# A change to a kernel

A Trainium2 kernel in raw Bass. Each change is traced through the code before it is run; then its result is given, and at the end why.

## The inputs

From the reference program:

~~~python
D_MODEL = 1024
BATCH = 1
SEQ = 128
DEPTH = 2
DEC_BATCH = 1
DEC_SEQ = 512
PAST_LEN = 128
GRID_W = 64
N_HEADS = 8
HEAD_DIM = 64
W_ATT = N_HEADS * HEAD_DIM
NA_ROWS = 8
NA_COLS = 16
NA_SPAN = 2 * NA_COLS
ROPE_BASE = 10000.0
Q_BLOCK = 128
W_CONV = 512
CONV_K = 31
W_POOL = 512
POOL_WINDOWS = (2, 4, 8, 16)
POOL_GROUP = W_POOL // len(POOL_WINDOWS)
W_SGU = 512
SGU_GROUPS = 4
SGU_GROUP_W = W_SGU // SGU_GROUPS
SGU_CHUNK = 128
N_BRANCH = 4
BRANCH_W = 512
N_EXPERTS = 16
EC_CAPACITY = 2
D_EXPERT = 1024
EPS = 1e-6
NEG_INF = -1e30
IN_SIZES = (W_ATT, W_ATT, W_ATT, 2 * W_CONV, W_POOL, W_SGU, W_SGU, N_BRANCH * D_MODEL)
D_IN = sum(IN_SIZES)
IN_SPLITS = tuple(int(s) for s in np.cumsum(IN_SIZES)[:-1])
kernel_name = "hybrid_diffusion_parallel_mixer_step"
_drawn_inputs = setup_inputs
def setup_inputs(seed: int = 0) -> dict:
    key = jax.random.key(seed)
    ks = iter(jax.random.split(key, 40))
    nrm = lambda shape, s: jax.random.normal(next(ks), shape, jnp.float32) * s
    D = D_MODEL
    return {
        'x_prompt': nrm((BATCH, SEQ, D), 1.0),
        'x_sample': nrm((DEC_BATCH, DEC_SEQ, D), 1.0),
        'cache_k': nrm((DEC_BATCH, DEPTH, N_HEADS, PAST_LEN, HEAD_DIM), 1.0),
        'cache_v': nrm((DEC_BATCH, DEPTH, N_HEADS, PAST_LEN, HEAD_DIM), 1.0),
        'c': nrm((DEC_BATCH, D), 1.0),
        'c_ctx': nrm((D,), 1.0),
        'w_ada': nrm((DEPTH, D, 6 * D), 0.5 * D ** -0.5),
        'b_ada': nrm((DEPTH, 6 * D), 0.02),
        'norm1_g': 1.0 + nrm((DEPTH, D), 0.02),
        'w_in': nrm((DEPTH, D, D_IN), D ** -0.5),
        'rpb': nrm((DEPTH, N_HEADS, 2 * NA_ROWS - 1, 2 * NA_COLS - 1), 0.1),
        'conv_w': nrm((DEPTH, CONV_K, W_CONV), CONV_K ** -0.5),
        'conv_b': nrm((DEPTH, W_CONV), 0.02),
        'conv_ln_g': 1.0 + nrm((DEPTH, W_CONV), 0.02),
        'conv_ln_b': nrm((DEPTH, W_CONV), 0.02),
        'pool_w': nrm((DEPTH, len(POOL_WINDOWS), POOL_GROUP, POOL_GROUP), POOL_GROUP ** -0.5),
        'pool_scale': 1.0 + nrm((DEPTH, W_POOL), 0.02),
        'sgu_ln_g': 1.0 + nrm((DEPTH, W_SGU), 0.02),
        'sgu_ln_b': nrm((DEPTH, W_SGU), 0.02),
        'sgu_w': nrm((DEPTH, SGU_GROUPS, SGU_CHUNK, SGU_CHUNK), SGU_CHUNK ** -0.5),
        'sgu_b': 1.0 + nrm((DEPTH, SGU_GROUPS, SGU_CHUNK), 0.02),
        'w_branch': nrm((DEPTH, N_BRANCH, BRANCH_W, D), BRANCH_W ** -0.5),
        'w_out': nrm((DEPTH, D, D), D ** -0.5),
        'norm2_g': 1.0 + nrm((DEPTH, D), 0.02),
        'w_router': nrm((DEPTH, D, N_EXPERTS), D ** -0.5),
        'w1': nrm((DEPTH, N_EXPERTS, D, D_EXPERT), D ** -0.5),
        'w3': nrm((DEPTH, N_EXPERTS, D, D_EXPERT), D ** -0.5),
        'w2': nrm((DEPTH, N_EXPERTS, D_EXPERT, D), D_EXPERT ** -0.5),
        'final_g': 1.0 + nrm((D,), 0.02),
    }
def setup_inputs(seed=0):
    import zlib
    import numpy as np
    out = dict(_drawn_inputs(seed))
    spreads = {}
    factors = {'cache_k': 3.915,
     'cache_v': 3.288,
     'norm1_g': 2.902,
     'rpb': 8.0,
     'conv_b': 7.116,
     'conv_ln_g': 8.0,
     'conv_ln_b': 21.395,
     'pool_scale': 8.0,
     'sgu_ln_g': 8.0,
     'sgu_ln_b': 8.0,
     'sgu_b': 8.0,
     'norm2_g': 6.863,
     'final_g': 7.448}
    for name, (base, spread) in spreads.items():
        noise = np.random.default_rng([zlib.crc32(name.encode()), seed]).standard_normal(out[name].shape)
        drawn = base * np.exp(spread * noise) if base else spread * noise
        out[name] = __import__('jax').numpy.asarray(drawn.astype(out[name].dtype))
    for name, factor in factors.items():
        out[name] = (out[name] * factor).astype(out[name].dtype)
    return out
~~~

## The kernel

This version passes the check below. Parts that the changes do not touch are left out, as marked.

~~~python
from contextlib import ExitStack
import numpy as np
import concourse.bass as bass
# ... lines 4 to 9 stand in the diff
P = 128
LAYERS = 2
D = 1024
KC = D // P
LAT, CTX = 512, 128
TOK = LAT + CTX
HALF = TOK // 2
TT = TOK // P
HEADS, HD = 8, 64
# ... lines 19 to 21 left out
BC = BW // P
# ... lines 23 to 27 left out
PLEN = PPAD + LAT + PPAD + CTX + PPAD
PCTX = PPAD + LAT + PPAD
NE = 16
CAPL, CAPC = 2 * LAT // NE, 2 * CTX // NE
CAP = CAPL + CAPC
HALVES = 2 * NE
# ... lines 34 to 44 left out
ADA_BLOCKS = 12
ADA_EARLY = (4, 4)
# ... lines 47 to 57 left out
HK = KC // 2
# ... lines 59 to 68 left out
EXP_BLOCKS = 6
FIRST_BLOCKS, LOOP_BLOCKS, LAST_BLOCKS = 4, 3 * (HALVES - 2), 2
STAGES = 4
SLOT_OF, FILL_OF, MIX_AT, EXP_AT, BLOCK_AT = [], [], [], [], [{}, {}]
# ... lines 73 to 103 left out
def staged_before(l, n):
# ... lines 105 to 111 stand in the diff
SQ_AT, ADD_AT, NORM_AT = {}, {}, {}
# ... lines 113 to 125 stand in the diff
    v_turned=5, v_tok=5, prob_pad=1, bias_built=24,
    s_done=20, s_ready=40, p_exp=40, p_norm=40, p_turned=40, pt_ready=40, o_done=20, o_ready=8,
    h_sum=4, h_third=1, sum_ready=104, gate_step=182, gate_copy=104, gate_sum=104, gate_sig=32, br_done=8, br_terms=12, br_sums=48, br_step=84, br_copy=48, br_sum=48, br_read=32, br_used=24, out_done=8, ctx_out_done=2, x_mixed=8, xc_mixed=2, ctx_squared=2, ctx_norm_sum=1, ctx_var=1, ctx_root=1, xc_norm=1, hc_act=4, hc_pool=4,
# ... lines 129 to 135 stand in the diff
        out[name] = at
        at += n
    return out, at
PAR, NPAR = _layout([("b_ada", 48), ("g1", KC), ("g2", KC), ("conv_b", BC), ("conv_g", BC),
# ... lines 140 to 148 left out
def step_kernel(nc, a):
    with ExitStack() as ctx:
        def sb(name, n):
            return ctx.enter_context(nc.sbuf_tensor(name, [P, n], F32))
        def sem(name):
            return ctx.enter_context(nc.semaphore(name))
        ring = sb("ring", SLOTS * 4096)
        region_x = sb("region_x", KC * TOK)
        hT = sb("hT", KC * TOK)
        region_m = sb("region_m", KC * TOK)
        region_b = sb("region_b", 3 * BC * TOK + BC * 656)
        region_r = sb("region_r", 7168)
# ... lines 161 to 163 left out
        sig = sb("sig", 2 * TOK)
        rstd = sb("rstd", 656)
# ... lines 166 to 169 left out
        PS = [ctx.enter_context(nc.psum_tensor(f"ps{i}", [P, 2, 512], F32)) for i in range(4)]
# ... lines 171 to 176 left out
        ones, ident, perm = con("ones", P), con("ident", P), con("perm", P)
        cosT, sinT = con("cos", LAT), con("sin", LAT)
        mod3 = mod[:, :].rearrange("p (c g) -> p c g", g=2)
        msc = mscale[:, :].rearrange("p (n k g) -> p n k g", n=2, g=2)
        sq2 = sq[:, :].rearrange("p (b t) -> p b t", b=2)
# ... lines 182 to 192 left out
        mod_next = sig[:, 0:96].rearrange("p (c g) -> p c g", g=2)
        ada_part = small[:, 80:112].rearrange("p (m g c) -> p m g c", m=4, g=4)
        zp = region_r[:, 0:4 * PLEN].rearrange("p (c t) -> p c t", c=BC)
        zp_flat = region_r[:, 0:4 * PLEN]
# ... lines 197 to 213 left out
        BK = BC // 2
# ... lines 215 to 244 left out
        ctx_sq = sig[:, 128:128 + KC * CTX].rearrange("p (k t) -> p k t", k=KC)
        nmax, rsum, rinv = small[:, 0:2], small[:, 2:4], small[:, 4:6]
        stats6 = small[:, 8:38].rearrange("p (t s) -> p t s", t=TT)
        stats2 = small[:, 38:48].rearrange("p (t s) -> p t s", t=TT)
# ... lines 249 to 258 stand in the diff
        HC = 4 * CAP
# ... lines 260 to 266 stand in the diff
        best_at = region_r[0:NE, 1408:1408 + CAP]
# ... lines 268 to 278 stand in the diff
        stage_in = [sem(f"stage_in{i}") for i in range(STAGES)]
        x_in = [sem("x_in0"), sem("x_in1")]
# ... lines 281 to 290 stand in the diff
            pool_d poolw_done pool_ready sgu_norm sgu_mixed sgu_ready turned roped
            v_turned v_tok prob_pad bias_built
            s_done s_ready p_exp p_norm p_turned pt_ready o_done o_ready
            h_sum h_third sum_ready gate_step gate_copy gate_sum gate_sig br_done br_terms br_sums br_step br_copy br_sum br_read br_used out_done ctx_out_done x_mixed xc_mixed ctx_squared ctx_norm_sum ctx_var ctx_root xc_norm hc_act hc_pool
# ... lines 295 to 301 stand in the diff
            n = {}
            def inc(ins, name=own, by=1):
                n[name] = n.get(name, 0) + by
                ins.then_inc(S[name], by)
                return n[name]
            def link(ins, name=own):
                eng.wait_ge(S[name], inc(ins, name))
            return link, inc
        def needs(eng, l):
            def need(name, n):
                eng.wait_ge(S[name], l * PER_LAYER[name] + n)
            return need
        @block.sync
        def _(sp):
# ... lines 316 to 324 left out
            for l in range(LAYERS):
# ... lines 326 to 338 left out
                for n, (name, p) in enumerate(MIX_ORDER[l]):
# ... lines 340 to 346 left out
                    if (l, n) == (0, 0):
                        sp.dma_start(first_block, a["w_conv0"]).then_inc(first_in, 16)
# ... lines 349 to 353 left out
                for n in range(SLOTS):
                    load(EXP_AT[l] + n, expert_block(n))
                need("h2_turned", TT)
                load_stage(SLOTS + 2)
# ... lines 358 to 369 stand in the diff
            sp.wait_ge(stored, 16 * KC)
            sp.wait_ge(kv_stored, 2 * 16 * LAYERS)
        @block.tensor
        def _(pe):
            pending = []
            def mm(*args, **kw):
                ins = pe.matmul(*args, **kw)
                if pending:
                    ins.then_inc(slot_used[pending.pop(0)], 1)
# ... lines 379 to 385 left out
            def columns(split):
                return ((0, 0, HALF), (1, HALF, TOK)) if split == "half" else ((0, 0, LAT), (1, LAT, TOK))
# ... lines 388 to 391 left out
            def norm_sum(key):
                if key[0] == "mix":
                    pe.wait_ge(S["square_used"], ADD_AT[key] + KC - 1)
                    mm(PS[2][:, 0, :], ones, rstd[:, 0:LAT], start=True, stop=True).then_inc(S["norm_sum"], 1)
                    return
                if key[1] == 0:
# ... lines 398 to 412 stand in the diff
                if k >= ACT_CHUNKS and where == "in":
                    pe.wait_ge(S["hc_ready"], (KC - ACT_CHUNKS) * l + k - ACT_CHUNKS + 1)
            def layer(l):
                need = needs(pe, l)
# ... lines 417 to 922 left out
                next_ada(("turn", 1), ("rows", 2), ("turn", 2), ("rows", 3), ("turn", 3))
# ... lines 924 to 931 stand in the diff
                        ins.then_inc(slot_used[pending.pop(0)], 1)
                    return ins
                def turn_rows(g, b=0):
                    if type(g) is int and g < 2:
                        pe.wait_ge(rows_in[0], l * (8 * NE) + 16)
                    else:
                        need("rows_split", g - 1)
                    for k in range(4):
# ... lines 940 to 952 stand in the diff
                        for k in range(KC):
                            for at in range(0, P, WCOLS):
                                z = (m, k, at) == (3, KC - 1, P - WCOLS)
                                ins = (pe.matmul if z else mm)(
# ... lines 957 to 959 left out
                    ins.then_inc(S[done], 1)
                    read(EXP_AT[l] + n)
                def expert_half(i, n, turns, second):
# ... lines 963 to 966 left out
                    if type(i) is not int or i:
                        need("xs_parked", i)
                    turn_rows(i + 2)
                    if type(i) is not int or i:
# ... lines 971 to 977 stand in the diff
                turn_rows(1, 1)
                expert_half(0, 0, 0, False)
# ... lines 980 to 1017 stand in the diff
        @block.scalar
        def _(sc):
# ... lines 1020 to 1022 left out
# ... lines 1023 to 1034 stand in the diff
                sc.activation(ap, ap, ACT.Sqrt).then_inc(S["root_ready"], 1)
            def modulate(l, norm, chunks=range(KC)):
                at = KC * NORM_AT["mix" if norm else "in", l]
                for k in chunks:
# ... lines 1039 to 1043 left out
                    sc.activation(h[:, k, 0:LAT], h[:, k, 0:LAT], ACT.Identity, scale=msc[:, norm, k, 0:1],
                                  bias=mod3[:, 24 * norm + k, 0:1]).then_inc(S["h_ready"], 1)
# ... lines 1046 to 1054 left out
            def layer(l):
# ... lines 1056 to 1073 left out
                def proj_in(q, between=None):
                    a_bank, c_bank, _, d_bank = proj_banks(q)
# ... lines 1076 to 1086 left out
                if l == 0:
# ... lines 1088 to 1093 left out
                    for n in range(4):
# ... lines 1095 to 1098 left out
                        if n == 1:
                            sc.dma_start(params[:, PAR_FIRST:], a["params"][0][:, PAR_FIRST:]).then_inc(S["params_in"], 16)
                            sc.dma_start(consts[:, CON_FIRST:], a["consts"][:, CON_FIRST:]).then_inc(consts_in, 16)
                else:
# ... lines 1103 to 1111 stand in the diff
                    ps = tile_of(name, 2 * (c % 2))
                    if c >= 2:
                        need("conv_in", 2 * (c - 1))
                    for b, t0, t1 in ((0, 0, LAT), (1, LAT, TOK)):
                        sc.activation(sig2[:, c % 2, t0:t1], ps[:, b, 0:t1 - t0], ACT.Sigmoid).then_inc(S["conv_sig"], 1)
                    ada_ps = PS[TILES.index(("ada", 4 + c // 2)) % 3]
                    if c in (1, 2):
# ... lines 1119 to 1125 stand in the diff
                        g, out = 2 * q + m, proj_tile(q, m)
                        sc.activation(zp[:, g, PPAD:PPAD + LAT], out[:, 0:LAT], ACT.Copy).then_inc(S["pool_in"], 1)
                        sc.activation(zp[:, g, PCTX:PCTX + CTX], out[:, LAT:TOK], ACT.Copy).then_inc(S["pool_in"], 1)
# ... lines 1129 to 1155 left out
                def conv_silu(c):
                    need("conv_norm", 2 + c + 1)
                    for t0, at, n in ((0, 0, LAT), (LAT, CCTX, CTX)):
                        last = sc.activation(br_conv[:, c, t0:t0 + n], br_conv[:, c, at:at + n], ACT.Silu,
                                             scale=par("conv_g", BC)[:, c:c + 1],
                                             bias=par("conv_beta", BC)[:, c:c + 1])
                    last.then_inc(S["conv_ready"], 1)
                def pool_out(g):
                    need("poolw_done", g + 1)
                    for b, t0, t1 in ((0, 0, LAT), (1, LAT, TOK)):
                        sc.activation(br_pool[:, g, t0:t1], PS[3][:, b, 0:t1 - t0], ACT.Copy,
                                      scale=par("pool_scale", BC)[:, g:g + 1]).then_inc(S["pool_ready"], 1)
# ... lines 1168 to 1314 left out
                def affinities_in(part):
                    need("aff_turned", part)
                    b, t0, t1 = ((0, 0, LAT), (1, LAT, TOK))[part - 1]
# ... lines 1318 to 1354 left out
                if l + 1 < LAYERS:
                    sc.dma_start(params[:, :], a["params"][l + 1]).then_inc(S["params_in"], 16)
                h_rows_out(2)
                next_ada(("turn", 0))
                exp_affinities(2)
                next_ada(("rows", 1))
                h_rows_out(3)
# ... lines 1362 to 1387 stand in the diff
                        sc.wait_ge(stage_in[at], 16 * (staged_before(l, n) + 1))
# ... lines 1389 to 1400 stand in the diff
        @block.vector
        def _(v):
            link, inc = linker(v, "dve_step")
            def add_square(key, k, n):
                v.wait_ge(S["squared"], SQ_AT[key] + k + 1)
                link(v.tensor_tensor(rstd[:, 0:n], rstd[:, 0:n], sq2[:, k % 2, 0:n], ALU.add), "square_used")
            def inverse_root(key, roots):
                v.wait_ge(S["norm_sum"], NORM_AT[key] + 1)
# ... lines 1409 to 1427 left out
            def modulation(l, norm, g, raw):
                n0, n1 = (0, 4 * ADA_EARLY[l]) if norm == 0 else (4 * ADA_EARLY[l], 48)
                v.wait_ge(S["mod_sum"], ADA_BLOCKS * l + n1 // 4)
                link(v.tensor_tensor(mod3[:, n0:n1, :], raw[:, n0:n1, :],
                                     par("b_ada", 48)[:, n0:n1].unsqueeze(2).broadcast_to([P, n1 - n0, 2]), ALU.add))
                link(v.scalar_tensor_tensor(msc[:, norm], mod3[:, 24 * norm + 8:24 * norm + 16, :], 1.0,
                                            par(g, KC).unsqueeze(2).broadcast_to([P, KC, 2]), ALU.add, ALU.mult),
                     "mod_ready")
            def layer(l):
# ... lines 1437 to 1449 left out
                def sum_tiles(q, step):
                    a_bank, c_bank, b_bank, _ = proj_banks(q)
# ... lines 1452 to 1733 left out
                def top(c, c0, t0, t1, cap):
# ... lines 1735 to 1748 left out
                for c in range(CAPL, CAP, 8):
                    top(c, CAPL, LAT, TOK, CAPC)
# ... lines 1751 to 1767 stand in the diff
                        return
                    at, slot = (n - SLOTS) % STAGES, SLOT_OF[EXP_AT[l] + n]
                    v.wait_ge(stage_in[at], 16 * (staged_before(l, n) + 1))
                    v.wait_ge(slot_used[slot], FILL_OF[EXP_AT[l] + n] + 1)
                    v.tensor_copy(ring[:, slot * 4096:(slot + 1) * 4096], stage[at]).then_inc(slot_loaded[slot], 16)
                v.sem_inc(S["y_copied"], 1)
                for g in range(2):
                    need("rows_turned", g + 1)
                    v.tensor_copy(flat(xs)[:, g * HC:(g + 1) * HC], PS[2][:, g, 0:HC]).then_inc(S["xs_ready"], 1)
                for i in range(HALVES):
                    e, half = divmod(i, 2)
                    need("rows_turned", i + 3)
# ... lines 1780 to 1788 stand in the diff
                        inc(v.tensor_tensor(sil[0], PS[0][:, 1, 0:HC], sil[0], ALU.mult), "b_used")
                    elif e < NE - 1:
                        need("xs_parked", i + 1)
                        v.tensor_copy(flat(xs), xs_next).then_inc(S["xs_ready"], 2)
# ... lines 1793 to 1796 left out
                    if half:
                        link(v.tensor_tensor(flat(act)[:, HC:2 * HC], PS[0][:, 1, 0:HC], sil[1], ALU.mult), "b_used")
                        v.tensor_copy(flat(act)[:, 0:HC], sil[0]).then_inc(S["act_ready"], 2)
                    if i == HALVES - 1:
# ... lines 1801 to 1819 stand in the diff
                layer(l)
            inverse_root(("in", LAYERS), 4 * LAYERS + 1)
            for k in range(KC):
                v.scalar_tensor_tensor(h[:, k, :], x[:, k, :], con("final_g", KC)[:, k:k + 1], rstd[:, 0:TOK],
                                       ALU.mult, ALU.mult).then_inc(out_ready, 1)
        @block.gpsimd
        def _(g):
            link, inc = linker(g, "pool_step")
            def ada_sum(l, n, raw):
                g.wait_ge(S["ada_part_in"], ADA_BLOCKS * l + n + 1)
# ... lines 1830 to 1838 left out
            def modulate_context(l, norm, chunks=range(KC)):
                at = KC * NORM_AT["mix" if norm else "in", l]
                for k in chunks:
# ... lines 1842 to 1845 left out
                    g.tensor_scalar(h[:, k, LAT:TOK], h[:, k, LAT:TOK], msc[:, norm, k, 1:2],
                                    mod3[:, 24 * norm + k, 1:2], ALU.mult, ALU.add).then_inc(S["hc_ready"], 1)
# ... lines 1848 to 1854 stand in the diff
                    ada_sum(l, n, mod3)
# ... lines 1856 to 1860 left out
                g.wait_ge(slot_used[SUM_SLOT], FILL_OF[at_sums] + 1)
# ... lines 1862 to 1892 left out
                def pool_chunk(c):
# ... lines 1894 to 1897 left out
                    for d in range(c + 1):
                        dst = (psum_a, psum_b)[d % 2]
# ... lines 1900 to 1984 left out
                for k in range(4, KC):
                    g.wait_ge(S["mod_ready"], mods(l, 1, k))
                    need("xc_norm", 1)
                    g.tensor_scalar(h[:, k, LAT:TOK], h[:, k, LAT:TOK], msc[:, 1, k, 1:2],
                                    mod3[:, 24 + k, 1:2], ALU.mult, ALU.add).then_inc(S["hc_pool"], 1)
                if l + 1 < LAYERS:
                    for n in range(ADA_EARLY[l + 1]):
# ... lines 1992 to 1998 stand in the diff
                    g.indirect_dma_start(out=xs_rows if e else xs_first, out_offset=None, in_=a["h_tok"],
                                         in_offset=bass.IndirectOffsetOnAxis(ap=slot_row[:, e:e + 1], axis=0))\
                        .then_inc(rows_in[e % 2], 16)
                def split_rows(n):
                    e = min(n, HALVES - 1) // 2
# ... lines 2004 to 2023 stand in the diff
                for i in range(HALVES):
                    n = i + 3
                    if n < HALVES + 2:
# ... lines 2027 to 2040 stand in the diff
    return [(pair, cb) for pair in range(PAIRS) for cb in (0, 1, 2, 3, None)]
# ... lines 2042 to 2049 left out
def _constants():
    half, nf = HD // 2, HD // 4
# ... lines 2052 to 2056 left out
    for part, pos in ((0, tok // GRID_W), (1, tok % GRID_W)):
        ang = (pos[:, None].astype(np.float32) * inv[None, :]).astype(np.float32)
        for s in range(2):
            rows = slice(part * half + s * nf, part * half + (s + 1) * nf)
# ... lines 2061 to 2067 left out
    for var, cb in enumerate((0, 1, 3)):
        col = cb * COLS + qcol
        start = np.clip(col - COLS // 2, 0, GRID_W - COLS)
        key = span_start(cb) + np.arange(32)
# ... lines 2072 to 2092 left out
def kernel(**inputs):
# ... lines 2094 to 2096 left out
    L = LAYERS
    tokens = np.concatenate([i["x_sample"][0], i["x_prompt"][0]], 0)
    w_in = i["w_in"]
    conv = w_in[:, :, 1536:2560].reshape(L, D, 2, BC, P)[:, :, ::-1].transpose(0, 1, 3, 2, 4).reshape(L, D, 1024)
# ... lines 2101 to 2104 left out
    at = {name: n for n, name in enumerate(PHASES)}
    gates = _blocks(w_in[:, :, 4096:], 2 * P).reshape(L, 4, 4, P, 2048)
# ... lines 2107 to 2122 left out
    row = lambda v: np.broadcast_to(v.reshape(L, 1, -1), (L, P, v[0].size))
# ... lines 2124 to 2142 left out
    arrays = {
        "x0": tokens.T.reshape(KC, P, TOK).transpose(1, 0, 2).reshape(P, -1),
        "cond": np.concatenate([np.stack([i["c"][0], i["c_ctx"]], -1).reshape(KC, P, 2).transpose(1, 0, 2)
# ... lines 2146 to 2152 stand in the diff
    arrays = {k: np.ascontiguousarray(v) for k, v in arrays.items()}
    nc = bacc.Bacc("TRN2", target_bir_lowering=False, num_devices=1)
    a = {k: nc.dram_tensor(f"in_{k}", v.shape, F32, kind="ExternalInput").ap() for k, v in arrays.items()}
# ... lines 2156 to 2164 stand in the diff
    r = run(nc, [{f"in_{k}": v for k, v in arrays.items()}], core_ids=[0]).results[0]
    y = r["out_y"].transpose(1, 0, 2).reshape(D, TOK).T
# ... lines 2167 to 2170 left out
~~~

## The check

Each version is built for the chip and then run in the instruction-level simulator with its race detector on. The run must end, and the outputs must be finite and agree with the reference within bounds. A version can fail by a data race, a semaphore race, a deadlock, NaN or inf, wrong values, a read of memory that it has not written, or a refusal by the build. The simulator fills memory that was never written with NaN and refuses most reads of bytes that still belong to an earlier tile.

## Change 1, to the kernel above

~~~diff
--- before.py
+++ after.py
@@ -4,6 +4,7 @@
 from concourse import mybir
 F32 = mybir.dt.float32
 U32 = mybir.dt.uint32
+I32 = mybir.dt.int32
 ALU = mybir.AluOpType
 ACT = mybir.ActivationFunctionType
 AX = mybir.AxisListType.X
@@ -105,7 +106,6 @@
     return l * -(-(EXP_BLOCKS * NE - SLOTS - (n - SLOTS) % STAGES) // STAGES) + (n - SLOTS) // STAGES
 def blocks_of(i):
     return [2 * i, 2 * i + 1, None] if i < 2 else [FIRST_BLOCKS + 3 * (i - 2) + b for b in range(3)]
-TAIL = [("A", k) for k in range(4)] + [("B", k) for k in range(4)] + [("AB", k) for k in range(4, KC)]
 def mods(l, norm, k):
     return k // 2 + 1 if (l, norm) == (0, 0) else 4 + 2 * l + norm
 SQUARES = [("in", 0), ("conv", 0), ("mix", 0), ("in", 1), ("conv", 1), ("mix", 1), ("in", 2)]
@@ -113,13 +113,14 @@
 _sq = _add = _norm = 0
 for _key in SQUARES:
     SQ_AT[_key], ADD_AT[_key] = _sq, _add
-    _sq += BC if _key[0] == "conv" else KC
-    _add += 3 if _key[0] == "conv" else 2 if _key[0] == "in" and _key[1] else KC - 1
+    _later = _key[0] == "in" and _key[1]
+    _sq += 0 if _later else BC if _key[0] == "conv" else KC
+    _add += 0 if _later else 3 if _key[0] == "conv" else KC - 1
     if _key[0] != "conv":
         NORM_AT[_key] = _norm
         _norm += 1
 PER_LAYER = dict(
-    x_stored=16, x_back=16, params_in=16, cache_in=32, ffn_zeroed=32, pads_zero=1,
+    x_stored=16, x_back=16, params_in=16, cache_in=32, pads_zero=1,
     tile_done=13, conv_sig=8, conv_in=8, pool_in=8, u_ready=4, zv_ready=5, q_in=8, k_in=8, v_in=8,
     conv_summed=1, conv_mean=1, conv_centred=8, conv_var=1, conv_norm=6, conv_ready=4,
     pool_d=4, poolw_done=4, pool_ready=8, sgu_norm=5, sgu_mixed=4, sgu_ready=4, turned=8, roped=8,
@@ -129,7 +130,7 @@
     logits=2, logit_rows=2, logit_turned=2, logit_sub=2, aff_exp=2, aff_ready=2, aff_turned=2, aff_copied=2,
     best_found=1, best_turned=1, slot_ready=1, h2_turned=5, h2_tok=5, h2_stored=80,
     rows_turned=34, rows_split=32, xs_parked=32, xs_ready=32, a_done=32, b_done=32, b_used=32, sil_ready=32, act_ready=32,
-    y_done=32, y_copied=33, y_turned=33, y_scaled=34, ffn_in0=16, ffn_in1=16, ffn_turned=12, ffn_added=24, half_added=3)
+    gates_wide=3, gates_in=3, index_ready=1, y_done=32, y_copied=33, y_scaled=32, y_added=15, x_ready=2, sq_act=4, sq_dve=4, sq_sum=2)
 def _layout(parts):
     at, out = 0, {}
     for name, n in parts:
@@ -249,10 +250,8 @@
         vroot = small[:, 48:53]
         merged = region_x[:, :].rearrange("p (k t) -> p k t", k=KC)
         h_tok = region_x[:, :].rearrange("p (t d) -> p t d", t=TT)
-        ffn_tok = h_tok
         xs_half = [region_b[0:CAP, b * 512:(b + 1) * 512] for b in range(2)]
         xs_first, xs_rows = region_b[0:CAP, 0:D], region_r[0:CAP, 640:640 + D]
-        y_tok = region_b[0:CAP, D:2 * D]
         affT = region_r[0:NE, 1664:2304]
         stage = [region_b[:, 2048:6144], region_b[:, 6144:10240], hT[:, 0:4096], region_x[:, 0:4096]]
         xs = region_r[:, 0:KC * CAP].rearrange("p (k c) -> p k c", k=KC)
@@ -260,7 +259,12 @@
         sil = [region_r[:, 3200 + b * HC:3200 + (b + 1) * HC] for b in range(2)]
         xs_next = region_r[:, 3840:3840 + KC * CAP]
         act = region_r[:, 4608:4608 + KC * CAP].rearrange("p (f c) -> p f c", f=KC)
-        yT = region_r[:, 5632:5632 + HC].rearrange("p (k c) -> p k c", k=4)
+        y_gated = [region_r[:, 1664:2304].rearrange("p (k c) -> p k c", k=KC),
+                   region_r[:, 2560:3200].rearrange("p (k c) -> p k c", k=KC)]
+        token_gates = region_b[:, 1024:1664].rearrange("p (k c) -> p k c", k=KC)
+        gates_wide = [hT[:, 4096:4576], hT[:, 4608:5088], region_x[:, 4096:4416]]
+        x_sq = region_x[:, :].rearrange("p (k t) -> p k t", k=KC)
+        index = rstd[0:NE, 176:256].bitcast(I32)
         logit_flat = region_r[:, 2560:3200]
         affW = region_r[0:NE, 640:1280]
         best = region_r[0:NE, 1280:1280 + CAP]
@@ -268,11 +272,7 @@
         aff = rstd[:, 0:80].rearrange("p (t e) -> p t e", t=TT)
         best_raw = region_r[0:NE, 1536:1536 + CAP].bitcast(U32)
         slot_gate = rstd[0:CAP, 80:80 + NE]
-        slot_half = rstd[0:CAP, 112:112 + 2 * NE].bitcast(U32)
         slot_row = rstd[0:CAP, 144:144 + NE].bitcast(U32)
-        last_at = rstd[0:CAP, 160:161]
-        token_no, place = region_r[0:CAP, 2560:3200], region_r[0:CAP, 1664:2304]
-        half_sum = sig[:, TOK:2 * TOK]
         rt_max, rt_sum = small[:, 56:61], small[:, 61:66]
         slot_loaded = [sem(f"slot_loaded{i}") for i in range(SLOTS)]
         slot_used = [sem(f"slot_used{i}") for i in range(SLOTS)]
@@ -281,10 +281,9 @@
         start_in, mod_in, consts_in, first_in = sem("start_in"), sem("mod_in"), sem("consts_in"), sem("first_in")
         cond_in, cond_ready = sem("cond_in"), sem("cond_ready")
         stored, kv_stored, bias_in = sem("stored"), sem("kv_stored"), sem("bias_in")
-        place_in, place_ready = sem("place_in"), sem("place_ready")
-        rows_in, rows_added = [sem("rows_in0"), sem("rows_in1")], [sem("rows_added0"), sem("rows_added1")]
+        rows_in = [sem("rows_in0"), sem("rows_in1")]
         out_ready = sem("out_ready")
-        names = """x_stored x_back params_in cache_in ffn_zeroed dve_step pool_step
+        names = """x_stored x_back params_in cache_in dve_step pool_step
             squared square_used norm_sum var_ready root_ready xr_ready h_ready hc_ready ada_rows ada_row_in ada_turned ada_part_in ada_half mod_sum mod_ready
             tile_done conv_sig conv_in pool_in u_ready zv_ready q_in k_in v_in
             pads_zero conv_summed conv_mean conv_centred conv_var conv_norm conv_ready
@@ -295,7 +294,7 @@
             logits logit_rows logit_turned logit_sub aff_exp aff_ready aff_turned aff_copied
             best_found best_turned slot_ready h2_turned h2_tok h2_stored
             rows_turned rows_split xs_parked xs_ready a_done b_done b_used sil_ready act_ready
-            y_done y_copied y_turned y_scaled ffn_in0 ffn_in1 ffn_turned ffn_added half_added""".split()
+            gates_wide gates_in index_ready y_done y_copied y_scaled y_added x_ready sq_act sq_dve sq_sum""".split()
         S = {n: sem(n) for n in names}
         block = ctx.enter_context(nc.Block())
         def linker(eng, own):
@@ -358,12 +357,6 @@
                 need("h2_stored", 16 * TT)
                 for n in range(SLOTS + 3, EXP_BLOCKS * NE):
                     load_stage(n)
-                last = EXP_AT[l] + EXP_BLOCKS * NE - 2
-                sp.wait_ge(slot_loaded[SLOT_OF[last]], 16 * (FILL_OF[last] + 1))
-                for half, each in enumerate((16 * (NE - 1), 16)):
-                    sp.wait_ge(rows_added[half], (l + 1) * each)
-                    sp.dma_start(ffn_tok[:, :, half * 512:(half + 1) * 512], a["ffn"][:, :, half * 512:(half + 1) * 512])\
-                        .then_inc(S[f"ffn_in{half}"], 16)
             for k in range(KC):
                 sp.wait_ge(out_ready, k + 1)
                 sp.dma_start(a["y"][:, k, :], h[:, k, :]).then_inc(stored, 16)
@@ -398,15 +391,12 @@
                     pe.wait_ge(S["square_used"], ADD_AT[key] + KC - 1)
                     over_partitions(PS[2], rstd, columns("half"), S["norm_sum"])
                     return
-                pe.wait_ge(S["half_added"], 3 * key[1])
-                for b, t0, t1 in columns("half"):
-                    pe.matmul(PS[1][:, b, 0:t1 - t0], ones, rstd[:, t0:t1], start=True, stop=False)
-                pe.wait_ge(S["square_used"], ADD_AT[key] + 2)
-                for b, t0, t1 in columns("half"):
-                    pe.matmul(PS[1][:, b, 0:t1 - t0], ones, half_sum[:, t0:t1], start=False, stop=False)
-                pe.wait_ge(S["squared"], SQ_AT[key] + KC)
-                for b, t0, t1 in columns("half"):
-                    last = pe.matmul(PS[1][:, b, 0:t1 - t0], ones, sq2[:, 1, t0:t1], start=False, stop=True)
+                need = needs(pe, key[1] - 1)
+                for step, (name, n, k) in enumerate((("sq_sum", 1, 4), ("sq_act", 3, 2), ("sq_sum", 2, 5), ("sq_act", 4, 3),
+                                                     ("sq_dve", 3, 6), ("sq_dve", 4, 7))):
+                    need(name, n)
+                    for b, t0, t1 in columns("half"):
+                        last = (pe.matmul if step else mm)(PS[1][:, b, 0:t1 - t0], ones, x_sq[:, k, t0:t1], start=step == 0, stop=step == 5)
                 last.then_inc(S["norm_sum"], 1)
             def h_chunk(where, l, k):
                 pe.wait_ge(S["h_ready"], KC * NORM_AT[where, l] + k + 1)
@@ -924,8 +914,17 @@
                 need("best_found", 1)
                 pe.transpose(PS[3][0:CAP, 0, 0:NE], best, ident[0:NE, 0:NE])
                 pe.transpose(PS[3][0:CAP, 0, NE:2 * NE], best_at, ident[0:NE, 0:NE]).then_inc(S["best_turned"], 1)
+                need("slot_ready", 1)
+                if l + 1 < LAYERS:
+                    pe.wait_ge(S["ada_part_in"], ADA_BLOCKS * (l + 1) + ADA_EARLY[l + 1])
+                for part, (ps, n) in enumerate(((PS[1][:, 1, :], 6), (PS[3][:, 0, :], 6), (PS[3][:, 1, :], 4))):
+                    for e in range(n):
+                        last = pe.matmul(ps[:, e * CAP:(e + 1) * CAP],
+                                         slot_gate[:, 6 * part + e:6 * part + e + 1].broadcast_to([CAP, P]),
+                                         ident[0:CAP, 0:CAP], start=True, stop=True)
+                    last.then_inc(S["gates_wide"], 1)
                 a_ps, b_ps = PS[0][:, 0, 0:HC], PS[0][:, 1, 0:HC]
-                y_ps, yt_ps = PS[1][:, 0, 0:HC], PS[3][:, 0, :]
+                y_ps = PS[1][:, 0, 0:HC]
                 def turn(*args):
                     ins = pe.transpose(*args)
                     if pending:
@@ -940,13 +939,6 @@
                         last = (pe.transpose if k == 3 else turn)(
                             PS[2][:, b, k * CAP:(k + 1) * CAP], xs_half[b][:, k * P:(k + 1) * P], ident[0:CAP, 0:CAP])
                     last.then_inc(S["rows_turned"], 1)
-                def turn_y(j):
-                    need("y_copied", j + 2)
-                    need("y_scaled", j + 2)
-                    for k in range(4):
-                        last = (pe.transpose if k == 3 else turn)(
-                            yt_ps[0:CAP, k * P:(k + 1) * P], yT[:, k, :], ident)
-                    last.then_inc(S["y_turned"], 1)
                 def expert_block(n, turns, ps, moving, done):
                     w = weights(EXP_AT[l] + n, turns)
                     for m in range(4):
@@ -971,7 +963,7 @@
                         need("b_used", i)
                     expert_block(n + 1, turns, b_ps, xs, "b_done")
                     if second:
-                        turn_y(i - 3)
+                        need("y_copied", i - 1)
                         need("act_ready", i - 1)
                         expert_block(n + 2, turns, y_ps, act, "y_done")
                 turn_rows(0, 0)
@@ -980,38 +972,12 @@
                 expert_half(1, 2, 0, False)
                 with pe.Fori(2, HALVES) as i:
                     expert_half(i, FIRST_BLOCKS, i - 2, True)
-                def tail(step):
-                    kind, k = TAIL[step]
-                    ps = PS[step % 2 * 2]
-                    if step >= 2:
-                        need("ffn_added", 2 * (step - 1))
-                    elif step:
-                        need("xs_parked", HALVES)
-                    else:
-                        need("b_used", HALVES)
-                    if "B" in kind:
-                        need("y_scaled", HALVES + 1 + k // 4)
-                        chunk = y_tok[:, k * P:(k + 1) * P]
-                        pe.wait_ge(place_ready, l + 1)
-                        for b, t0, t1 in columns("group"):
-                            last = pe.matmul(ps[:, b, 0:t1 - t0], chunk, place[:, t0:t1], start=True, stop=kind == "B")
-                    if "A" in kind:
-                        need(f"ffn_in{k // 4}", 16)
-                        for t in range(TT):
-                            out, rows = ps[:, t // 4, (t % 4) * P:(t % 4 + 1) * P], ffn_tok[:, t, k * P:(k + 1) * P]
-                            last = pe.transpose(out, rows, ident) if kind == "A" else \
-                                pe.matmul(out, rows, ident, start=False, stop=t >= 3)
-                    last.then_inc(S["ffn_turned"], 1)
                 for b in range(LAST_BLOCKS):
-                    turn_y(HALVES - 3 + b)
+                    need("y_copied", HALVES - 1 + b)
                     need("act_ready", HALVES)
                     expert_block(FIRST_BLOCKS + LOOP_BLOCKS + b, 0, y_ps, act, "y_done")
-                for step in range(len(TAIL)):
-                    if step == 2:
-                        turn_y(HALVES - 1)
-                    tail(step)
+                norm_sum(("in", l + 1))
                 assert not pending
-                norm_sum(("in", l + 1))
             pe.wait_ge(cond_ready, 1)
             for l in range(LAYERS):
                 layer(l)
@@ -1023,12 +989,9 @@
             sc.wait_ge(cond_in, 16)
             sc.activation(cond[:, :], cond[:, :], ACT.Silu).then_inc(cond_ready, 1)
             def square(key, k, src, n):
-                halves = key[0] == "in" and key[1]
-                if halves and k in (3, 5):
-                    sc.wait_ge(S["half_added"], 3 * (key[1] - 1) + (1 if k == 3 else 3))
-                elif k >= 7 if halves else k >= 3:
-                    sc.wait_ge(S["square_used"], ADD_AT[key] + (1 if halves else k - 2))
-                dst = half_sum[:, 0:n] if halves and k == 4 else sq2[:, k % 2, 0:n] if k else rstd[:, 0:n]
+                if k >= 3:
+                    sc.wait_ge(S["square_used"], ADD_AT[key] + k - 2)
+                dst = sq2[:, k % 2, 0:n] if k else rstd[:, 0:n]
                 sc.activation(dst, src, ACT.Square).then_inc(S["squared"], 1)
             def root(var, ap):
                 sc.wait_ge(S["var_ready"], var)
@@ -1103,9 +1066,6 @@
                     modulate(l, 0)
                 sc.dma_start(a["x_store"], region_m[:, :]).then_inc(S["x_stored"], 16)
                 need("pads_zero", 1)
-                for half in range(2):
-                    sc.dma_start(a["ffn"][:, :, half * 512:(half + 1) * 512], zp_flat[:, 0:2560].rearrange("p (t d) -> p t d", t=TT))\
-                        .then_inc(S["ffn_zeroed"], 16)
                 need("params_in", 16)
                 for c in range(BC):
                     name = f"conv{c // 2}"
@@ -1119,7 +1079,6 @@
                         ada_rows_beside(name, ada_ps)
                     if c in (1, 3):
                         ada_parts_beside(name, ada_ps)
-                need("ffn_zeroed", 32)
                 for q in (0, 1):
                     proj_in(q, (lambda: ada_parts_beside("pool", PS[2])) if q % 2 else None)
                     for m in range(2):
@@ -1362,26 +1321,16 @@
                 affinities_in(2)
                 h_rows_out(4)
                 next_ada(("turn", 1), ("rows", 2), ("turn", 2), ("rows", 3), ("turn", 3))
-                need("logit_turned", 2)
-                sc.dma_start(token_no, a["token_no"]).then_inc(place_in, 16)
-                def scale_y(j):
-                    e, half = divmod(j, 2)
-                    need("y_turned", j + 2)
-                    if (e, half) == (NE - 1, 1):
-                        sc.wait_ge(rows_added[1], 16 * (l + 1))
-                    elif e:
-                        sc.wait_ge(rows_added[0], l * (16 * (NE - 1)) + 16 * e)
-                    sc.activation(y_tok[:, half * 512:(half + 1) * 512], PS[3][0:CAP, 0, :], ACT.Copy,
-                                  scale=slot_gate[:, e:e + 1]).then_inc(S["y_scaled"], 1)
-                need("slot_ready", 1)
-                sc.sem_inc(S["y_scaled"], 2)
+                for part, (ps, n) in enumerate(((PS[1][:, 1, :], 6), (PS[3][:, 0, :], 6), (PS[3][:, 1, :], 4))):
+                    need("gates_wide", part + 1)
+                    if part == 2:
+                        need("h2_stored", 16 * TT)
+                    sc.activation(gates_wide[part][:, 0:n * CAP], ps[:, 0:n * CAP], ACT.Copy).then_inc(S["gates_in"], 1)
                 for i in range(HALVES):
                     need("a_done", i + 1)
                     if i >= 2:
                         need("act_ready", i // 2 * 2)
                     sc.activation(sil[i % 2], PS[0][:, 0, 0:HC], ACT.Silu).then_inc(S["sil_ready"], 1)
-                    if i >= 3:
-                        scale_y(i - 3)
                     n = (blocks_of(i)[2] or 0) + SLOTS
                     if SLOTS < n < EXP_BLOCKS * NE:
                         at, slot = (n - SLOTS) % STAGES, SLOT_OF[EXP_AT[l] + n]
@@ -1389,12 +1338,9 @@
                         sc.wait_ge(slot_used[slot], FILL_OF[EXP_AT[l] + n] + 1)
                         sc.activation(ring[:, slot * 4096:(slot + 1) * 4096], stage[at], ACT.Copy)\
                             .then_inc(slot_loaded[slot], 16)
-                for j in range(HALVES - 3, HALVES):
-                    scale_y(j)
-                need("y_scaled", HALVES + 2)
-                for k in range(KC):
-                    need("ffn_added", 2 * (k + 5))
-                    square(("in", l + 1), k, x[:, k, :], TOK)
+                need("x_ready", 2)
+                for k in range(4):
+                    sc.activation(x_sq[:, k, :], x[:, k, :], ACT.Square).then_inc(S["sq_act"], 1)
                 root(3 * l + 4, rstd[:, 0:TOK])
             for l in range(LAYERS):
                 layer(l)
@@ -1751,17 +1697,27 @@
                 link(v.tensor_copy(best_at[:, 0:CAPL], best_raw[:, 0:CAPL]))
                 link(v.tensor_scalar(best_at[:, CAPL:CAP], best_raw[:, CAPL:CAP], float(LAT), None, ALU.add), "best_found")
                 need("best_turned", 1)
-                for half in range(2):
-                    link(v.tensor_scalar(slot_half.rearrange("p (e b) -> p e b", b=2)[:, :, half],
-                                         PS[3][0:CAP, 0, NE:2 * NE], 2.0, float(half), ALU.mult, ALU.add))
                 link(v.tensor_copy(slot_row, PS[3][0:CAP, 0, NE:2 * NE]))
-                v.tensor_copy(last_at, PS[3][0:CAP, 0, 2 * NE - 1:2 * NE])
                 link(v.tensor_copy(slot_gate, PS[3][0:CAP, 0, 0:NE]), "slot_ready")
                 flat = lambda t: t.rearrange("p k c -> p (k c)")
+                link(v.tensor_copy(index, best_at), "index_ready")
+                for g, (c0, c1) in enumerate(((0, CAPL), (CAPL, CAP))):
+                    link(v.tensor_copy(token_gates[:, :, c0:c1],
+                                       mod3[:, 40:48, g:g + 1].broadcast_to([P, KC, c1 - c0])))
                 def copy_y(j):
+                    e, half = divmod(j, 2)
+                    rows = slice(4 * half, 4 * half + 4)
                     need("y_done", j + 1)
-                    need("y_turned", j + 1)
-                    v.tensor_copy(flat(yT), PS[1][:, 0, 0:HC]).then_inc(S["y_copied"], 1)
+                    if j == 0:
+                        need("gates_in", 3)
+                    if e >= 2:
+                        need("y_added", e - 1)
+                    gates = gates_wide[e // 6][:, e % 6 * CAP:(e % 6 + 1) * CAP]
+                    v.tensor_tensor(y_gated[e % 2][:, rows, :], PS[1][:, 0, 0:HC].rearrange("p (k c) -> p k c", k=4),
+                                    gates.unsqueeze(1).broadcast_to([P, 4, CAP]), ALU.mult).then_inc(S["y_copied"], 1)
+                    need("y_copied", j + 2)
+                    v.tensor_tensor(y_gated[e % 2][:, rows, :], y_gated[e % 2][:, rows, :], token_gates[:, rows, :],
+                                    ALU.mult).then_inc(S["y_scaled"], 1)
                 def to_ring(m):
                     n = m + SLOTS
                     if n >= EXP_BLOCKS * NE:
@@ -1780,9 +1736,6 @@
                     v.tensor_copy(xs_next[:, half * HC:(half + 1) * HC], PS[2][:, 0, 0:HC]).then_inc(S["xs_parked"], 1)
                     w1, w3, w2 = blocks_of(i)
                     to_ring(w1)
-                    if i == 3:
-                        v.wait_ge(place_in, 16 * (l + 1))
-                        v.tensor_scalar(place, token_no, last_at, None, ALU.is_equal).then_inc(place_ready, 1)
                     need("b_done", i + 1)
                     need("sil_ready", i + 1)
                     if half == 0:
@@ -1801,19 +1754,20 @@
                         to_ring(w3)
                 copy_y(HALVES - 2)
                 copy_y(HALVES - 1)
-                def add_later_square(k):
-                    v.wait_ge(S["squared"], SQ_AT["in", l + 1] + k + 1)
-                    link(v.tensor_tensor(half_sum, half_sum, sq2[:, k % 2, 0:TOK], ALU.add), "square_used")
-                for step, (kind, k) in enumerate(TAIL):
-                    need("ffn_turned", step + 1)
-                    for g, (b, t0, t1) in enumerate(((0, 0, LAT), (1, LAT, TOK))):
-                        link(v.scalar_tensor_tensor(x[:, k, t0:t1], PS[step % 2 * 2][:, b, 0:t1 - t0],
-                                                    mod3[:, 40 + k, g:g + 1], x[:, k, t0:t1], ALU.mult, ALU.add), "ffn_added")
-                    if step == 7 and l + 1 < LAYERS:
-                        v.wait_ge(S["params_in"], 16 * (l + 2))
-                        modulation(l + 1, 0, "g1", mod_next)
-                    if k >= 6:
-                        add_later_square(k - 1)
+                need("y_scaled", HALVES)
+                need("y_added", NE - 1)
+                add_slots(nc, v, mybir.EngineType.DVE, index, NE - 1, x, y_gated, CAP // 2, CAP).then_inc(S["x_ready"], 1)
+                if l + 1 < LAYERS:
+                    v.wait_ge(S["params_in"], 16 * (l + 2))
+                    modulation(l + 1, 0, "g1", mod_next)
+                need("x_ready", 2)
+                for k in (4, 5):
+                    link(v.tensor_tensor(x_sq[:, k, :], x[:, k, :], x[:, k, :], ALU.mult), "sq_dve")
+                for k in (4, 5):
+                    need("sq_act", k - 3)
+                    v.tensor_tensor(x_sq[:, k, :], x_sq[:, k, :], x_sq[:, k - 4, :], ALU.add).then_inc(S["sq_sum"], 1)
+                for k in (6, 7):
+                    v.tensor_tensor(x_sq[:, k, :], x[:, k, :], x[:, k, :], ALU.mult).then_inc(S["sq_dve"], 1)
                 if l + 1 < LAYERS:
                     normalise(("in", l + 1), 4 * l + 5)
             for l in range(LAYERS):
@@ -1848,7 +1802,7 @@
             def layer(l):
                 need = needs(g, l)
                 if l:
-                    g.wait_ge(S["ffn_turned"], l * PER_LAYER["ffn_turned"])
+                    g.wait_ge(S["x_ready"], l * PER_LAYER["x_ready"])
                 link(g.memset(ypad, 0.0))
                 g.memset(zp, 0.0).then_inc(S["pads_zero"], 1)
                 for n in range(ADA_EARLY[0] if l == 0 else 0):
@@ -1992,7 +1946,7 @@
                         ada_sum(l + 1, n, mod_next)
                 need("slot_ready", 1)
                 need("h2_stored", 16 * TT)
-                need("ffn_zeroed", 32)
+                need("index_ready", 1)
                 def fetch_rows(e):
                     if e > 1:
                         need("rows_split", 2 * e - 2)
@@ -2004,20 +1958,13 @@
                     g.wait_ge(rows_in[e % 2], l * (8 * NE) + 16 * (e // 2 + 1))
                     need("rows_turned", n if n > 2 else 1)
                     g.tensor_copy(xs_half[0], xs_rows[:, n % 2 * 512:(n % 2 + 1) * 512]).then_inc(S["rows_split"], 1)
-                def add_rows(j):
-                    e, half = divmod(j, 2)
-                    if e < NE - 2:
-                        if half:
-                            need("y_scaled", j + 3)
-                            g.indirect_dma_start(out=a["ffn_tok"], in_=y_tok, in_offset=None, compute_op=ALU.add,
-                                                 out_offset=bass.IndirectOffsetOnAxis(ap=slot_row[:, e:e + 1], axis=0))\
-                                .then_inc(rows_added[0], 16)
-                        return
-                    need("y_scaled", j + 3)
-                    g.indirect_dma_start(out=a["ffn_rows"], in_=y_tok[:, half * 512:(half + 1) * 512], in_offset=None,
-                                         compute_op=ALU.add,
-                                         out_offset=bass.IndirectOffsetOnAxis(ap=slot_half[:, j:j + 1], axis=0))\
-                        .then_inc(rows_added[half], 16)
+                def add_rows(e):
+                    need("y_scaled", 2 * e + 2)
+                    if e:
+                        need("y_added", e)
+                    last = e == NE - 1
+                    ins = add_slots(nc, g, mybir.EngineType.Pool, index, e, x, y_gated, 0, CAP // 2 if last else CAP)
+                    ins.then_inc(S["x_ready" if last else "y_added"], 1)
                 fetch_rows(0)
                 fetch_rows(1)
                 split_rows(2)
@@ -2027,14 +1974,20 @@
                         split_rows(n)
                         if n % 2 and n // 2 + 1 < NE:
                             fetch_rows(n // 2 + 1)
-                    if i >= 3:
-                        add_rows(i - 3)
-                add_rows(HALVES - 3)
-                for k in range(1, 4):
-                    g.wait_ge(S["squared"], SQ_AT["in", l + 1] + k + 1)
-                    link(g.tensor_tensor(rstd[:, 0:TOK], rstd[:, 0:TOK], sq2[:, k % 2, 0:TOK], ALU.add), "half_added")
+                    if i >= 3 and i % 2:
+                        add_rows((i - 3) // 2)
+                add_rows(NE - 1)
             for l in range(LAYERS):
                 layer(l)
+def add_slots(nc, eng, which, index, e, x, y_gated, c0, c1):
+    for c in range(c0, c1, 8):
+        _, at = nc.values_load_multi_w_load_instructions(
+            index[e:e + 1, c:c + 8], engines=(which,), min_val=0, max_val=TOK - 1,
+            skip_runtime_bounds_check_because="top-k places are columns of a row of TOK")
+        for n in range(8):
+            token = x[:, :, bass.ds(at[n], 1)]
+            last = eng.tensor_tensor(token, token, y_gated[e % 2][:, :, c + n:c + n + 1], ALU.add)
+    return last
 def span_start(cb):
     return min(max(cb * COLS - COLS // 2, 0), GRID_W - 2 * COLS)
 def attention_units():
@@ -2146,7 +2099,6 @@
                                 .reshape(P, -1), np.zeros((P, 30), np.float32)], 1),
         "consts": consts, "params": params, "bias": bias,
         "w_conv0": weight_block(0, "conv0", 0), "w_mix0": w_mix[0], "w_mix1": w_mix[1], "w_ada": w_ada, "w_pair": w_pair, "w_exp": w_exp, "w_first": w_first, "w_last": w_last,
-        "token_no": np.broadcast_to(np.arange(TOK, dtype=np.float32), (CAP, TOK)),
         "ck": i["cache_k"][0].reshape(L, PAIRS, 2, P, HD).transpose(0, 2, 4, 1, 3).reshape(L, P, PAIRS, P),
         "cv": i["cache_v"][0].transpose(0, 2, 1, 3).reshape(L, P, BW),
     }
@@ -2156,9 +2108,6 @@
     a["x_store"] = nc.dram_tensor("x_store", (P, KC * TOK), F32, kind="Internal").ap()
     a["h_rows"] = nc.dram_tensor("h_rows", (2 * TOK, D // 2), F32, kind="Internal").ap()
     a["h_tok"] = a["h_rows"].rearrange("(t b) d -> t (b d)", b=2)
-    a["ffn_rows"] = nc.dram_tensor("ffn_rows", (2 * TOK, D // 2), F32, kind="Internal").ap()
-    a["ffn_tok"] = a["ffn_rows"].rearrange("(t b) d -> t (b d)", b=2)
-    a["ffn"] = a["ffn_rows"].rearrange("(t p b) d -> p t (b d)", p=P, b=2)
     for name, shape in (("y", (P, KC, TOK)), ("new_k", (L, P, PAIRS, CTX)), ("new_v", (L, CTX, BW))):
         a[name] = nc.dram_tensor(f"out_{name}", shape, F32, kind="ExternalOutput").ap()
     step_kernel(nc, a)
~~~

### Trace

1. Hunks in order.
- Constants: adds `I32`, drops `TAIL`. Later "in" norms no longer count in `SQ_AT`/`ADD_AT`. New counts: `gates_wide=3`, `gates_in=3`, `index_ready=1`, `y_scaled=32`, `y_added=15`, `x_ready=2`, `sq_act=4`, `sq_dve=4`, `sq_sum=2`.
- Views: `y_gated` in region_r, `token_gates` in region_b, `gates_wide` in hT/region_x, `x_sq` over region_x, `index` in rstd. `y_tok`, `yT`, `place`, `slot_half` and `half_sum` go.
- Sync: the ffn load goes.
- PE: norm_sum reads `x_sq` into PS[1]. Gate matmuls go to PS[1] bank 1 and both PS[3] banks. `turn_y` and `tail` go.
- Scalar: ffn zeroing and `scale_y` go; gate copies and four squares come.
- DVE: index, token gates, a two-step `copy_y`, half of the last expert's adds, squares.
- Pool: scatter DMAs become `add_slots`, with addresses from registers.
- Host: `token_no` and the ffn tensors go.

2. Sizes. CAPL=64, CAPC=16, CAP=80, HC=320, TOK=640. `gates_wide` parts are 480, 480 and 320 wide; 480 fits a 512-element bank. hT has 5120 columns, so 4608:5088 fits, clear of stage 2 (0:4096). The third, region_x 4096:4416, is clear of stage 3. `y_gated` at 1664:2304 and 2560:3200 lies between `xs_rows` (640:1664) and `sil` (3200). `token_gates` 1024:1664 starts where `xs_half` ends and stops before stage 0 at 2048. `index` 176:256 misses `slot_gate` 80:96 and `slot_row` 144:160.

3. Gate matmul: lhsT is `slot_gate` column e broadcast to [80,128], rhs is the 80x80 identity. Each output row is the gate list of e. Every matmul has start=True in one bank; that clears bits, not data, per the Trainium skill's PSUM page, and nothing accumulates, so packing six is safe. PS[3] bank 0 held the best transposes; DVE read them before `slot_ready`, for which PE waits.

4. Can PS[1] bank 1 or PS[3] bank 1 still have a reader? At l=0 PE waits for `ada_part_in` 16. At l=1 only `slot_ready` stands here; the waits of the h2 and affinity transposes are left out, so this stays open. The affinity copies precede `best_found`, since the top-k consumes them.

5. Gate copies by scalar. hT 4096: onward was h; its transposes and logits are earlier PE work, and matmuls complete in program order, so `gates_wide` covers them. The third copy overwrites `h_tok`; `need("h2_stored", 16 * TT)` closes that DMA read.

6. Index. `best_at` lies under `xs_rows` 640:1664. Could a fetch overwrite it first? Pool now has `need("index_ready", 1)` before any fetch, and the index copy raises it. PE's transpose reads finished before `slot_ready`. Conversion to I32 keeps whole numbers; ctx places already have +512, so the range is 0..639.

7. `copy_y`. j=0: `y_done` 1, `gates_in` 3, product to rows 0:4 of `y_gated[0]`; `y_copied` goes from 1 to 2, and `need("y_copied", 2)` separates the in-place second product. j=4 (e=2) waits `y_added` 1, meaning expert 0 has been added out of buffer 0. j=31 (e=15) waits 14, meaning expert 13 is done. There is one PSUM input, and all starts are partition 0. Totals are 33 and 32, matching the table.

8. PE reuse of y_ps: at i the block j=i-2 waits `y_copied` i-1, i.e. `copy_y(i-3)`. The last two wait 31 and 32, hence copies 29 and 30. No overwrite of an unread y.

9. Removed transposes used to release a ring slot through `turn`. Can its later release deadlock? The pending release now rides on the first mm of block n+2, after `y_copied` i-1, `act_ready` i-1 and that block's load. `act_ready` i-1 is given by DVE no later than iteration i-1. The old `turn_y` already waited for `y_copied`. That block's own load needs a slot from SLOTS blocks back, not slot n+1, as long as SLOTS exceeds one, and the code uses `SLOTS + 3` alongside several ring slots. After the last block the first norm mm pops the remaining entry, so the assert holds.

10. Pool cycle. i=3: split 6, then `add_rows(0)` waits `y_scaled` 2. That needs PE's y block 1, which runs at i=3 with rows up to 5; split 5 preceded. i=15: split 18, fetch 10, add 6 waits `y_scaled` 14. i=31: add 14 waits 30. After it add 15 waits 32 and `y_added` 15. DVE's `copy_y(2e)` needs Pool's trip 2e-1, before its own. No cycle shows.

11. Adds into x. Within one expert the tokens are distinct top-k columns. Across experts tokens repeat; Pool waits `y_added` e, raised by the last instruction of the previous expert. The GPSIMD page of the Trainium skill warns that Pool instructions are not ordered between cores, yet each core works its own partitions here, in order, and the wait covers all cores. Expert 15 is split: Pool 0:40, DVE 40:80, after DVE's `need("y_added", NE - 1)`. The token columns differ, so the bytes are disjoint provided the detector compares actual addresses.

12. Registers load eight indices from row e on the engine that uses them. 40 and 80 are multiples of 8. The helper's return form is not printed. Pool touches only SBUF.

13. Squares. Both engines wait `x_ready` 2. Scalar writes chunks 0..3 (columns 0:2560). DVE writes 4,5, links, then adds 0 after `sq_act` 1 and 1 after `sq_act` 2; then 6,7. PE sums 4+0, 2, 5+1, 3, 6, 7: all eight once. DVE chunk 6 covers the third gate buffer, whose reads ended with `y_scaled` 32. Stage 3 has been consumed by then, as the ring copies fed blocks whose y is complete. PS[1] bank 0 was read by `copy_y(31)` before `x_ready`.

14. Next layer. Pool clears `ypad` and `zp` after `x_ready`. `zp` is region_r, free of `y_gated` reads on both engines. The definition of `ypad` is left out; region_b has a `BC * 656` tail, and x_sq is in region_x. rstd, with `index`, is rewritten only after norm_sum, which follows both engines' adds. mod3 columns 40:48 are copied before modulation rewrites 0:16. Counts for ("conv",1) begin at 20, matching the 8+4+8 squares. `ffn_zeroed` waits guarded only the removed DMA; `pads_zero` still precedes scalar's zp writes.

15. Weighing. No printed line yields a certain fault. The riskiest access is the concurrent dynamic write to x for expert 15; distinct top-k tokens plus `need("y_added", NE - 1)` close it. The residue is PS[1] bank 1 at the last layer, which would be a data race. A pass is the forecast.

Verdict before the run: it passes the check (chance of passing: 73 in 100).

### Result

The version failed with a data race.

~~~text
RaceCondition: Single-core race (core 0)
READ(region_x) without proper synchronization with prior op WRITE(region_x) which is DVE instruction #2108, but this READ is only synchronized with DVE instructions through #2107.
Prior Instruction I-15454 : DVE TensorTensor wait:S[x_ready]>=4 out=[dt.float32@region_x_set+2560:[[5120, 128], [1, 640]]] in=[dt.float32@region_m_set+2560:[[5120, 128], [1, 640]], dt.float32@region_m_set+2560:[[5120, 128], [1, 640]]] op=AluOpType.mult  update:S[sq_dve]++1
Current Instruction I-15459 : DVE TensorTensor wait:S[sq_act]>=5 out=[dt.float32@region_x_set+2560:[[5120, 128], [1, 640]]] in=[dt.float32@region_x_set+2560:[[5120, 128], [1, 640]], dt.float32@region_x_set:[[5120, 128], [1, 640]]] op=AluOpType.add  update:S[sq_sum]++1
~~~

## Trying a fix

The message names two DVE instructions of layer 1: the square of chunk 4 (column 2560, `x_ready` >= 4) and the add that reads it (`sq_act` >= 5). `link` waits for the count that `inc` keeps in `n`, but the change raises `sq_dve` for chunks 6 and 7 by a bare `then_inc`. Layer 0 therefore leaves the semaphore at 4 and `n` at 2. In layer 1 the squares of chunks 4 and 5 raise it to 5 and 6, while their links wait for 3 and 4, already reached, so nothing orders the add behind the square. One repair is to count all four raises; passing the squares of 6 and 7 through `inc` does so without adding a wait. The other new linked names, `index_ready` and `slot_ready`, show no bare raise.

~~~diff
--- before.py
+++ after.py
@@ -1768,5 +1768,5 @@
                     v.tensor_tensor(x_sq[:, k, :], x_sq[:, k, :], x_sq[:, k - 4, :], ALU.add).then_inc(S["sq_sum"], 1)
                 for k in (6, 7):
-                    v.tensor_tensor(x_sq[:, k, :], x[:, k, :], x[:, k, :], ALU.mult).then_inc(S["sq_dve"], 1)
+                    inc(v.tensor_tensor(x_sq[:, k, :], x[:, k, :], x[:, k, :], ALU.mult), "sq_dve")
                 if l + 1 < LAYERS:
                     normalise(("in", l + 1), 4 * l + 5)
~~~

Layer 0 now leaves both the counter and the semaphore at 4, so the links of layer 1 wait for 5 and 6, the values that their own squares produce. The semaphore still rises by four per layer, so the waits of PE for `sq_dve` 3 and 4 keep their meaning, and no new wait can deadlock. The risk left is a fault in the last sum or in the values that this race hid; layer 0 ran the same code without a report. Chance of passing: 88 in 100.

The patched version passed the check.

The run confirms that counting all four raises closes the reported race; the patched version was not run on a chip. The patch cures the fault. It gives up no part of the change: layer 1 waits after each of the first two squares, as layer 0 already did. The cause lists `slot_ready` among the "other new linked names", but the kernel already linked that name; of its two examples `index_ready` alone is new. The printed lines show no other place to mend.

## Why change 1 failed

The rule that decides the case comes from the message: a DVE read of an earlier DVE write needs proper synchronization, here a wait. The Trainium skill's VectorE page agrees that the DRAIN does not make it safe. Before the change DVE did not square these chunks: the scalar engine did, DVE waited for `squared`, and the adds that DVE made into its sums all went through `link` on `square_used`.

On a chip, harm is unlikely (not run). The page measures that one intervening DVE op removes the staleness, and chunk 5's square intervenes. That is a measurement, not a guarantee for this form.

The trace in hindsight. Step 13 went wrong. It says "DVE writes 4,5, links, then adds 0" and takes the word `link` as closing the order, without computing the value waited for in each layer. Step 14 went on to the next layer but never carried this count over. Step 15's "No printed line yields a certain fault" is therefore false as well, since the printed lines give the stale wait.

Step 10 also errs: at i=15, n is 18, which is even, so `if n % 2 and n // 2 + 1 < NE` fetches nothing. Expert 10 is fetched at i=16, where n=19. Its finding of no cycle is unaffected.

The doubt left open about PS[1] bank 1 concerns lines that the patched version keeps unchanged, and that version passed the check.

To carry over. When a change mixes a helper that counts its own increments with bare `then_inc` on the same semaphore, compute the helper's wait in the second layer against the semaphore's real value.
